# A change to a kernel

A Trainium2 kernel in raw Bass. Each change is traced through the code before it is run; then its result is given, and at the end why.

## The inputs

From the reference program:

~~~python
D_MODEL = 1024
BATCH = 1
SEQ = 512
DEPTH = 2
N_A_LAYERS = DEPTH // 2
N_B_LAYERS = DEPTH - N_A_LAYERS
EXPAND = 2
D_A = EXPAND * D_MODEL
POOL_WINDOWS = (2, 4, 8, 16)
N_POOL_GROUPS = len(POOL_WINDOWS)
POOL_GW = D_A // N_POOL_GROUPS
ATTN_PAIRS = ((128, 1), (512, 4), (2048, 16))
N_GROUPS = len(ATTN_PAIRS)
N_HEADS = 16
HEAD_DIM = D_MODEL // N_HEADS
D_B = N_HEADS * HEAD_DIM
BLK = 128
DN_ALPHA = (2 * DEPTH) ** 0.25
DN_BETA = (8 * DEPTH) ** -0.25
LN_EPS = 1e-5
NEG_INF = -1e30
DEPTH_2 = 1
MIX_W = 1024
CONV_K = 3
CONV_GROUPS = 8
HEAD_DIM_2 = 64
N_KV = 4
HPG = N_HEADS // N_KV
KV_W = N_KV * HEAD_DIM_2
L_CMP = 32
STRIDE_CMP = 16
CMP_HIDDEN = 128
L_SEL = 64
N_SEL_BLOCKS = 16
WINDOW = 512
Q_BLOCK = 16
CHUNK = 128
GM_GROUPS = 8
GM_GW = MIX_W // GM_GROUPS
N_BRANCH = 3
EPS = 1e-6
NEG = -1e30
A_OFF = 0
A_COLS = 4 * MIX_W
B_OFF = A_OFF + A_COLS
B_COLS = 2 * MIX_W + 6 * KV_W + 3 * N_HEADS
C_OFF = B_OFF + B_COLS
C_COLS = 3 * MIX_W
G_OFF = C_OFF + C_COLS
def setup_inputs(seed=0):
    out = dict(first_inputs(seed))
    for name, value in second_inputs(seed + 1).items():
        if name != "x":
            out[name + "_2"] = value
    for name, value in third_inputs(seed + 2).items():
        if name != "x":
            out[name + "_3"] = value
    return out
def setup_inputs(seed=0):
    import zlib
    import numpy as np
    out = dict(_drawn_inputs(seed))
    spreads = {}
    factors = {'norm2_w_3': 3.184}
    for name, (base, spread) in spreads.items():
        noise = np.random.default_rng([zlib.crc32(name.encode()), seed]).standard_normal(out[name].shape)
        drawn = base * np.exp(spread * noise) if base else spread * noise
        out[name] = __import__('jax').numpy.asarray(drawn.astype(out[name].dtype))
    for name, factor in factors.items():
        out[name] = (out[name] * factor).astype(out[name].dtype)
    return out
~~~

## The kernel

This version passes the check below. Parts that the changes do not touch are left out, as marked.

~~~python
import math
import numpy as np
import concourse.bass as bass
from concourse import mybir
from contextlib import ExitStack
F32 = mybir.dt.float32
F32R = mybir.dt.float32r
ACT = mybir.ActivationFunctionType
ALU = mybir.AluOpType
AX = mybir.AxisListType
P = 128
S = 512
D = 1024
KT = D // P
# ... lines 15 to 18 left out
NH, HD, NG = 16, 64, 3
# ... lines 20 to 23 left out
FT = 22
WINDOWS = (2, 4, 8, 16)
MASKED = 1e33
CTX = 256
CH = 128
# ... lines 29 to 51 left out
    at, out = 0, {}
# ... lines 53 to 95 left out
def build(nc, d, out_t):
# ... lines 97 to 99 left out
    with ctx:
# ... lines 101 to 114 left out
        def sem(name):
            phase_sems.append(nc.alloc_semaphore(name=name))
            return phase_sems[-1]
# ... lines 118 to 133 left out
        psum = ctx.enter_context(nc.psum_tensor("psum", [P, 8, S], F32))
# ... lines 135 to 143 left out
        def pcol(name, i=0):
            return par[:, PCOL[name] + i:PCOL[name] + i + 1]
        def ccol(name, i=0, n=1):
            return con[:, CCOL[name] + i:CCOL[name] + i + n]
        ident = ccol("identity", 0, P)
        mean_d = ccol("mean_d", 0, P)
        mean_h = ccol("mean_h", 0, P)
        w_in = [lasting(f"w_in{s}") for s in range(RING)]
        w_used = lasting("w_used")
        w_split = lasting("w_split")
# ... lines 154 to 157 left out
        bk_free = [lasting(f"bk_free{b}") for b in range(8)]
        bk_uses = [0] * 8
        split_no, split_tiles = {}, {}
# ... lines 161 to 163 left out
        def bank_take(pe, b):
            if bk_uses[b]:
                pe.wait_ge(bk_free[b], bk_uses[b])
            bk_uses[b] += 1
# ... lines 168 to 208 left out
        def halve_tiles(pool, t0, n):
            for t in range(t0, t0 + n):
# ... lines 211 to 215 left out
                if t == 0:
# ... lines 217 to 225 left out
                    pool.drain().then_inc(w_split, 1)
# ... lines 227 to 230 left out
                pool.drain().then_inc(w_split, 1)
        def parts_of(t, width=P):
            return (w.rearrange("p (b m) -> p b m", m=width) for w in (hi_part(t), lo_part(t)))
        def three(out, w_hi, w_lo, a_hi, a_lo, start, stop):
            nc.tensor.matmul(out, w_hi, a_hi, start=start, stop=False)
            nc.tensor.matmul(out, w_hi, a_lo, start=False, stop=False)
            return nc.tensor.matmul(out, w_lo, a_hi, start=False, stop=stop)
        def tile_columns(pe, t, bank, hi, lo, k0=0, n_k=KT, lo_sem=None, kept=None, midway=None,
                         ks=range(KT)):
            pe.wait_ge(w_split, split_no[t] + 1)
            w_hi, w_lo = parts_of(t)
# ... lines 242 to 254 left out
        def tiles_together(pe, jobs, hi, lo, lo_sem):
            parts = []
            for t, bank in jobs:
                pe.wait_ge(w_split, split_no[t] + 1)
# ... lines 259 to 273 left out
        def residual_norm(block, w0, per_out, a_hi, a_lo, a_sem, resid, z, h, h_hi, h_lo, sq0, scale_of,
# ... lines 275 to 284 left out
            power_in, var_in = sem(name + "power"), sem(name + "var")
# ... lines 286 to 310 left out
            def _(pe):
                def held_mean():
                    bank_take(pe, 4)
                    pe.wait_ge(held_in, 1)
                    nc.tensor.matmul(psum[:, 4], mean_d, st[:, 1], start=True, stop=True).then_inc(centre_in, 1)
                AHEAD = 3
                for m in range(KT):
                    midway = held_mean if m == KT - 2 else None
                    if m < begun:
                        if m == 0:
                            pe.wait_ge(a_sem, AHEAD)
                            tile_columns(pe, w0 + 1, out_bank(begun), a_hi, a_lo, ks=range(AHEAD))
                            pe.wait_ge(w_split, split_no[w0] + 1)
                            pe.wait_ge(a_sem, KT)
                        w_hi, w_lo = parts_of(w0)
# ... lines 326 to 340 left out
                nc.tensor.matmul(psum[:, 7], mean_d, z[:, KT - 1], start=False, stop=True).then_inc(shift_in, 1)
# ... lines 342 to 348 left out
                nc.tensor.matmul(psum[:, 5], mean_d, sq[(KT - 1) % 6], start=False, stop=True).then_inc(power_in, 1)
                stay_busy(pe, 6, 5 if square_next is None else 4)
            @block.vector
            def _(dve):
                def finish(m):
                    if before_finish is not None:
                        before_finish(dve, m)
                    if begun and m < begun - 1:
                        dve.wait_ge(rest_done, m + 1)
                    else:
                        dve.wait_ge(w_used, tiles_used(m))
                    if m < begun:
                        nc.vector.tensor_tensor(z[:, m], z[:, m], psum[:, m % 4], ALU.add).then_inc(bk_free[m % 4], 1)
                    else:
                        nc.vector.scalar_tensor_tensor(z[:, m], resid[:, m], ALPHA, psum[:, out_bank(m)],
                                                       ALU.mult, ALU.add).then_inc(bk_free[out_bank(m)], 1)
# ... lines 365 to 369 left out
                def scale(k):
                    nc.vector.scalar_tensor_tensor(z[:, k], z[:, k], scale_of(k), psum[:, 5], ALU.mult,
                                                   ALU.mult).then_inc(scaled_k, 1)
# ... lines 373 to 427 left out
            def _(act):
                def shifted(k):
                    nc.scalar.activation(h[:, k], z[:, k], ACT.Identity, bias=bias_of(k)).then_inc(h_late_in, 1)
                nc.scalar.preload_act_table_set(LN_EXP)
                for k in range(KT):
# ... lines 433 to 435 left out
                    nc.scalar.activation(sq[k % 6], z[:, k], ACT.Square).then_inc(squared, 1)
                act.wait_ge(shift_in, 1)
                nc.scalar.activation(shift_sq, psum[:, 7], ACT.Square).then_inc(shift_sq_in, 1)
# ... lines 439 to 441 left out
                nc.scalar.activation(psum[:, 5], st[:, 0], ACT.Exp, scale=-0.5).then_inc(rooted_s, 1)
                if square_next is None:
                    for k in range(KT):
                        act.wait_ge(scaled_k, k + 1)
                        nc.scalar.activation(h_hi[k], z[:, k], ACT.Identity, bias=bias_of(k)).then_inc(h_hi_in, 1)
# ... lines 447 to 466 left out
        def first_block(block):
# ... lines 468 to 526 left out
            def _(pe):
                w_hi, w_lo = parts_of(0)
# ... lines 529 to 532 left out
                for k in range(KT):
# ... lines 534 to 536 left out
                    elif k == 2:
                        pe.wait_ge(w_split, split_no[0] + 1)
# ... lines 539 to 610 left out
            def _(pe):
                for j in range(8):
                    t = C0 + j
                    pe.wait_ge(w_split, split_no[t] + 1)
                    w_hi, w_lo = parts_of(t)
# ... lines 616 to 706 left out
            def _(pe):
                for i in range(6):
                    g = i % 3
                    for q in range(4):
                        t = V0 + 4 * i + q
                        pe.wait_ge(w_split, split_no[t] + 1)
                        w_hi, w_lo = parts_of(t, S)
# ... lines 714 to 803 left out
            def evacuate(act, p, i):
# ... lines 805 to 810 left out
                else:
# ... lines 812 to 814 left out
                    nc.scalar.activation(out, src, ACT.Copy,
                                         scale=HD ** -0.5 if i < 3 else 1.0).then_inc(bk_free[b], 1)
# ... lines 817 to 837 left out
            def _(pe):
# ... lines 839 to 859 left out
                def output_begin(m, k):
                    w_hi, w_lo = parts_of(O0 + m)
                    b = 1 if m % 2 == 0 else 6
                    if k == 0:
                        pe.wait_ge(w_split, split_no[O0 + m] + 1)
# ... lines 865 to 1023 left out
            def pre_square(act, k, src, bias):
                if k >= 4:
                    act.wait_ge(pre_summed, k - 3)
                nc.scalar.activation(pre_sq[:, k % 4], src, ACT.Square, bias=bias).then_inc(pre_squared, 1)
# ... lines 1028 to 1032 left out
        def hybrid_block(block, squared, summed_k, x_in, x_late_in, shifted):
# ... lines 1034 to 1049 left out
            END = t
# ... lines 1051 to 1113 left out
            def _(pe):
# ... lines 1115 to 1123 left out
                for q in range(4):
                    w = at["v", q]
                    pe.wait_ge(w_split, split_no[w] + 1)
                    w_hi, w_lo = parts_of(w, S)
# ... lines 1128 to 1168 left out
            def _(act):
# ... lines 1170 to 1172 left out
                nc.scalar.activation(psum[:, 4], st[:, 0], ACT.Exp, scale=-0.5).then_inc(rooted_s, 1)
                for k in range(KT):
                    act.wait_ge(scaled_k, k + 1)
                    nc.scalar.activation(h_hi[k], h[:, k], ACT.Identity, bias=mod2[:, k:k + 1]).then_inc(h_hi_in, 1)
# ... lines 1177 to 1207 left out
                for i in range(2):
                    nc.scalar.activation(hid[i], psum[:, i, 0:4 * N_CMP], ACT.Silu,
                                         bias=hb[:, i:i + 1]).then_inc(bk_free[i], 1)
                act.drain().then_inc(hid_in, 1)
                act.wait_ge(w_used, at["q", 0] + 1)
                nc.scalar.activation(qt[:, 0], psum[:, 7], ACT.Copy, scale=HD ** -0.5).then_inc(bk_free[7], 1)
# ... lines 1214 to 1346 left out
            def _(act):
                def exp(n):
# ... lines 1349 to 1351 left out
                    for c, (lo, hi) in enumerate(((0, N_CMP), (32, 32 + w), (32 + w, 32 + 2 * w))):
                        nc.scalar.activation(score[b][:, lo:hi], score[b][:, lo:hi], ACT.Exp,
                                             bias=nmax[b][:, c:c + 1], accum_out=rsum[b][:, c:c + 1])
                    act.drain().then_inc(exp_done, 1)
                def evacuate(job):
# ... lines 1357 to 1363 left out
                    elif kind == "q":
                        nc.scalar.activation(qt[:, m % 2], psum[:, 7], ACT.Copy, scale=HD ** -0.5).then_inc(bk_free[7], 1)
# ... lines 1366 to 1530 left out
            o_sq, o_sum, o_root = sem("p_o_sq"), sem("p_o_sum"), sem("p_o_root")
# ... lines 1532 to 1552 left out
            def _(pe):
# ... lines 1554 to 1564 left out
                for job in post[1:]:
# ... lines 1566 to 1572 left out
                    elif kind == "gv":
                        q = m % 4
                        pe.wait_ge(w_split, split_no[at[job]] + 1)
                        w_hi, w_lo = parts_of(at[job], S)
# ... lines 1577 to 1598 left out
                    else:
# ... lines 1600 to 1604 left out
                        if m == 1:
                            pe.wait_ge(vec_added, 1)
                            nc.tensor.matmul(psum[:, 6, 0:CTX], mean_d, stc[:, 1], start=True, stop=True).then_inc(c_sum, 1)
                pe.wait_ge(o_sum, KT - 2)
                nc.tensor.matmul(psum[:, 7], mean_d, sto[:, 1], start=True, stop=False)
                pe.wait_ge(o_sq, KT)
                nc.tensor.matmul(psum[:, 7], mean_d, sqo[:, (KT - 1) % 2], start=False, stop=True).then_inc(o_mean, 1)
                for b in (4, 5, 6):
                    bk_uses[b] += 1
                for hd in range(N_CT // 2):
# ... lines 1615 to 1627 left out
                    for t in range(2):
                        w = CT0 + 2 * hd + t
                        pe.wait_ge(w_split, split_no[w] + 1)
                        w_hi, w_lo = parts_of(w)
# ... lines 1632 to 1651 left out
            def _(sp):
# ... lines 1653 to 1657 left out
                load_tiles(sp, t, END + N_CT + RING - t)
            @block.scalar
            def _(act):
# ... lines 1661 to 1672 left out
                def take(job):
# ... lines 1674 to 1679 left out
                    if kind in ("br0", "br1", "br2"):
# ... lines 1681 to 1685 left out
                        if kind == "br2":
# ... lines 1687 to 1692 left out
                            if m == KT - 1:
# ... lines 1694 to 1696 left out
                                for k in range(KT):
                                    nc.scalar.activation(sqc[:, k], ctx_h[:, k], ACT.Square).then_inc(c_sq, 1)
# ... lines 1699 to 1723 left out
                    elif kind == "u":
                        nc.scalar.activation(yg[:, m], psum[:, b], ACT.Gelu_apprx_tanh).then_inc(bk_free[b], 1)
                        act.drain().then_inc(u_in, 1)
                        if m == 1:
                            act.wait_ge(var_in, 1)
                            nc.scalar.activation(stats[:, 56:60], stats[:, 48:56].rearrange(
                                "p (j c) -> p j c", c=2)[:, :, 1], ACT.Sqrt, bias=ccol("eps"))
                            act.drain().then_inc(root_in, 1)
                    elif kind == "gz":
# ... lines 1733 to 1744 left out
                    elif kind == "g2":
                        nc.scalar.activation(sig2[:, m], psum[:, b], ACT.Sigmoid).then_inc(bk_free[b], 1)
                        act.drain().then_inc(g2_in, 1)
                    else:
                        if m >= 2:
                            act.wait_ge(o_sum, max(1, m - 2))
                        nc.scalar.activation(zo[:, m], psum[:, b], ACT.Copy)
                        nc.scalar.activation(sqo[:, m % 2], psum[:, b], ACT.Square).then_inc(bk_free[b], 1)
                        act.drain().then_inc(o_sq, 1)
                        if m == 1:
                            nc.scalar.preload_act_table_set(LN_EXP)
                            act.wait_ge(c_sum, 1)
                            nc.scalar.activation(stc[:, 0], psum[:, 6, 0:CTX], ACT.Ln, bias=ccol("eps"))
                            act.drain()
                            nc.scalar.activation(psum[:, 6, 0:CTX], stc[:, 0], ACT.Exp, scale=-0.5).then_inc(c_root, 1)
                            act.wait_ge(a_in, 1)
                        if 2 <= m < 6:
                            for k in (2 * m - 4, 2 * m - 3):
                                act.wait_ge(c_scaled, k + 1)
                                nc.scalar.activation(ctx_hi[k], ctx_h[:, k], ACT.Identity, scale=a1c[:, k:k + 1],
                                                     bias=mod3[:, k, 1:2])
                                nc.scalar.activation(ctx_h[:, k], ctx_h[:, k], ACT.Identity, scale=a1c[:, k:k + 1],
                                                     bias=mod3[:, k, 1:2])
# ... lines 1768 to 1775 left out
                nc.scalar.activation(sto[:, 0], psum[:, 7], ACT.Ln, bias=ccol("eps"))
                act.drain()
                nc.scalar.activation(psum[:, 7], sto[:, 0], ACT.Exp, scale=-0.5).then_inc(o_root, 1)
# ... lines 1779 to 1782 left out
                for k in range(KT):
# ... lines 1784 to 1792 left out
                    nc.scalar.activation(square, x[:, k], ACT.Square).then_inc(x_sq, 1)
                act.wait_ge(x_sum, KT - X_ADDED + 1)
                nc.scalar.activation(stx[:, 0], psum[:, 6], ACT.Ln, bias=ccol("eps"))
                act.drain()
                nc.scalar.activation(psum[:, 6], stx[:, 0], ACT.Exp, scale=-0.5).then_inc(x_root, 1)
                gate_out_c(0)
                gate_out_c(1)
                for k in range(KT):
                    act.wait_ge(x_scaled, k + 1)
                    nc.scalar.activation(n_hi[k], hn[:, k], ACT.Identity, scale=a1[:, k:k + 1],
                                         bias=mod3[:, k, 0:1])
                    nc.scalar.activation(hn[:, k], hn[:, k], ACT.Identity, scale=a1[:, k:k + 1],
                                         bias=mod3[:, k, 0:1])
# ... lines 1806 to 1809 left out
            def _(dve):
# ... lines 1811 to 1895 left out
                def add_o(m):
                    dve.wait_ge(o_sq, m + 1)
                    nc.vector.tensor_tensor(o_acc if m < KT - 2 else sto[:, 1], o_acc if m > 1 else sqo[:, 0],
                                            sqo[:, m % 2], ALU.add).then_inc(o_sum, 1)
# ... lines 1900 to 1917 left out
                dve.wait_ge(o_root, 1)
# ... lines 1919 to 1946 left out
            w_at[0] = END + N_CT
# ... lines 1948 to 1952 left out
        def recurrent_heads(block, hn, n_lo_in, kept_in):
# ... lines 1954 to 1957 left out
            END = H0 + 8 * KT
# ... lines 1959 to 1973 left out
            def _(sp):
                sp.wait_ge(kept_in, 32 * KEPT)
                load_tiles(sp, T0 + RING, END - T0)
# ... lines 1977 to 1991 left out
            def _(pe):
# ... lines 1993 to 2003 left out
                for job in mixed:
                    kind, i = job
                    t = at_x[job]
                    pe.wait_ge(w_split, split_no[t] + 1)
                    if kind == "c":
                        w_hi, w_lo = parts_of(t)
                        if i % 2 == 0:
                            bank_take(pe, 7)
                        for k in range(KT):
                            last = three(psum[:, 7, i % 2 * CTX:(i % 2 + 1) * CTX], w_hi[:, k], w_lo[:, k], ctx_hi[k],
                                         ctx_lo[k], k == 0, k == KT - 1)
                    else:
                        w_hi, w_lo = parts_of(t, S)
                        for kk in range(2):
# ... lines 2018 to 2020 left out
                            for j in range(6):
                                if k == 0:
                                    bank_take(pe, j)
                                at = slice(j % 4 * P, (j % 4 + 1) * P)
                                a_hi, a_lo = (n_hi[k][:, at], n_lo[k][:, at]) if j < 4 else (ctx_hi[k][:, at], ctx_lo[k][:, at])
                                nc.tensor.matmul(psum[:, j], a_hi, w_hi[:, kk], start=(k == 0), stop=False)
                                nc.tensor.matmul(psum[:, j], a_lo, w_hi[:, kk], start=False, stop=False)
                                last = nc.tensor.matmul(psum[:, j], a_hi, w_lo[:, kk], start=False,
# ... lines 2029 to 2033 left out
            def _(act):
                def inputs(hd):
# ... lines 2036 to 2039 left out
                    nc.scalar.activation(kc[hd % 2], src, ACT.Sigmoid, scale=-1.0)
                    act.drain().then_inc(ct_in, 1)
                def logs(hd):
                    act.wait_ge(ct_clip, hd + 1)
                    nc.scalar.activation(lc[hd % 2], lc[hd % 2], ACT.Ln).then_inc(ct_log, 1)
                def decays(hd):
# ... lines 2046 to 2049 left out
                    nc.scalar.activation(kcd[hd % 2][:, 1], rc[:, 1, 0:CTX], ACT.Exp)
                    nc.scalar.activation(kcd[hd % 2][:, 0], rc[:, 0, 1:CTX + 1], ACT.Exp, scale=-1.0,
                                         bias=rc[:, 0, CTX:CTX + 1])
# ... lines 2053 to 2072 left out
                for r in range(4):
                    strip = slice(32 * r, 32 * r + 32)
# ... lines 2075 to 2077 left out
                for p in range(KT // 2):
# ... lines 2079 to 2090 left out
                    elif p == 1:
                        gate_out_c(5)
                        keys(1)
                    elif p == 2:
# ... lines 2095 to 2165 left out
            def chunk(c):
                return slice(c * CH, (c + 1) * CH)
# ... lines 2168 to 2188 left out
            def squares(act, hd):
# ... lines 2190 to 2192 left out
                nc.scalar.activation(o_r, psum[:, 6], ACT.Square).then_inc(sq_done, 1)
            def root_log(act, hd):
                act.wait_ge(var_done, hd + 1)
                b = var_bank(hd)
                nc.scalar.activation(o_r, psum[:, b], ACT.Ln, bias=ccol("eps")).then_inc(bk_free[b], 1)
            def root_exp(act):
                act.drain()
                nc.scalar.activation(o_r, o_r, ACT.Exp, scale=-0.5).then_inc(rt_done, 1)
# ... lines 2201 to 2203 left out
            def head_out(dve, hd):
                dve.wait_ge(rt_done, hd + 1)
                dve.wait_ge(gate_in, hd + 1)
                nc.vector.scalar_tensor_tensor(yg[:, hd], psum[:, 6], pcol("gnorm_w"), o_r, ALU.mult,
# ... lines 2208 to 2211 left out
            def _(pe):
                def project_half(hd, part, half):
# ... lines 2214 to 2220 left out
                    for k in range(4 * half, 4 * half + 4):
                        w_hi, w_lo = (lo_part(u).rearrange("p (b m) -> p b m", m=P) for u in (t, t + 1))
                        last = three(psum[:, b], w_hi[:, k], w_lo[:, k], n_hi[k], n_lo[k], k == 0, k == KT - 1)
                    if half:
                        last.then_inc(w_used, n_t)
                def tail_half(i, half):
                    t, b = END + 2 * i, (0, 1, 0, 0)[i]
# ... lines 2228 to 2231 left out
                    w_hi, w_lo = (lo_part(u).rearrange("p (b m) -> p b m", m=P) for u in (t, t + 1))
                    for k in range(4 * half, 4 * half + 4):
                        last = three(psum[:, b], w_hi[:, k], w_lo[:, k], n_hi[k], n_lo[k], k == 0, k == KT - 1)
                    if half:
                        last.then_inc(w_used, 2)
                def level_strip(i, r):
                    key = slice(32 * r, 32 * r + 32)
# ... lines 2239 to 2242 left out
                    return key, slice(at, at + w)
# ... lines 2244 to 2309 left out
            def _(act):
                def gates(hd, part):
# ... lines 2312 to 2316 left out
                    nc.scalar.activation(k_s[t][:, hd % 2], psum[:, t], ACT.Sigmoid,
                                         scale=-1.0).then_inc(bk_free[t], 1)
                    if t:
                        act.drain().then_inc(front_in, 1)
                def logs(hd):
                    act.wait_ge(clipped, hd + 1)
                    nc.scalar.activation(lf, lf, ACT.Ln).then_inc(logged, 1)
                    if hd == 0:
                        act.wait_ge(ct_kv, 2)
                    for t in range(2):
                        nc.scalar.activation(keyed[t], k_s[t][:, hd % 2], ACT.Ln,
                                             bias=ccol("tiny")).then_inc(logged, 1)
# ... lines 2329 to 2339 left out
                def level_exp(s):
                    act.wait_ge(diff_done, s - s // NS + 1)
                    nc.scalar.activation(lev[(s + 1) % 3], lev[(s + 1) % 3], ACT.Exp).then_inc(exp_done, 1)
                def key_decays(hd):
# ... lines 2344 to 2348 left out
                    nc.scalar.activation(kd[:, 1], keyed[1], ACT.Exp)
                    for c in range(4):
                        nc.scalar.activation(kd[:, 0, chunk(c)], keyed[0][:, chunk(c)], ACT.Exp, scale=-1.0,
                                             bias=rf[:, c, CH - 1:CH])
                    nc.scalar.activation(e_end[:, 0:4], rf[:, :, CH - 1], ACT.Exp)
                    nc.scalar.activation(e_end[:, 4:8], total_b, ACT.Exp).then_inc(kd_done, 1)
                def query_decays(hd):
# ... lines 2356 to 2358 left out
                    nc.scalar.activation(qd[:, 0].rearrange("p (c n) -> p c n", n=CH), rf, ACT.Exp)
                    for c in range(4):
                        last = nc.scalar.activation(qd[:, 1, chunk(c)], rb[:, c], ACT.Exp, scale=-1.0,
                                                    bias=total_b[:, c:c + 1])
# ... lines 2363 to 2369 left out
                def copy_far(s):
# ... lines 2371 to 2376 left out
                    for r in range(n):
                        at = slice((r ^ 1) * w, ((r ^ 1) + 1) * w)
                        p = slice(r * w, (r + 1) * w)
# ... lines 2380 to 2383 left out
                def spread_near(hd):
                    act.wait_ge(bk_free[3], score_freed[NS * hd + NS - 1])
                    for r in range(4):
                        strip = slice(32 * r, 32 * r + 32)
# ... lines 2388 to 2391 left out
                def tail_sigmoid(i):
                    act.wait_ge(w_used, END + 4 * i + 2)
# ... lines 2394 to 2404 left out
                for hd in range(KT):
                    for i in range(NS):
# ... lines 2407 to 2419 left out
                        elif i + 2 >= NS and hd + 1 < KT:
# ... lines 2421 to 2443 left out
                        elif i in (2, 5):
                            tail_sigmoid(i // 3)
                        elif i == 4:
                            high(0)
                            high(1)
                        elif i == 7:
# ... lines 2450 to 2452 left out
            def _(dve):
# ... lines 2454 to 2511 left out
                def pick(s):
# ... lines 2513 to 2518 left out
                    elif hd >= 2:
# ... lines 2520 to 2553 left out
                for hd in range(KT):
                    for i in range(NS):
# ... lines 2556 to 2570 left out
                        elif i + 2 >= NS and hd + 1 < KT:
# ... lines 2572 to 2588 left out
            w_at[0] = END
            return head_done, out_done, b_in, y_hi_in, sig_b0, outputs, mean_square, squares, roots, head_out
        def recurrent_tail(block, mod, a2, head_done, out_done, b_in, y_hi_in, sig_b0, outputs, mean_square, squares,
# ... lines 2592 to 2623 left out
            D0 = U0 + 2 * FT
            END = D0 + FT
            to_split(T0 + 2 * KEPT_TAIL, END - T0 - 2 * KEPT_TAIL)
# ... lines 2627 to 2634 left out
            A_HI = ()
            y_lo_in = sem("t_y_lo")
            g_in, c_in = sem("t_g_in"), sem("t_c_in")
            glu_done, hg_done, conv_done = sem("t_glu_done"), sem("t_hg_done"), sem("t_conv_done")
            mean_done, squared = sem("t_mean_done"), sem("t_squared")
            rooted_s, scaled_k = sem("t_rooted"), sem("t_scaled")
            c_hi_in, c_lo_in = sem("t_c_hi"), sem("t_c_lo")
            mg_raw, mg_hi_in, mg_lo_in = sem("t_mg_raw"), sem("t_mg_hi"), sem("t_mg_lo")
            x_done, sq_done, sum_done = sem("t_x_done"), sem("t_sq_done"), sem("t_sum_done")
            sq_added, o_added = sem("t_sq_added"), sem("t_o_added")
            root2, scaled2 = sem("t_root2"), sem("t_scaled2")
            h_hi_in, h_lo_in = sem("t_h_hi"), sem("t_h_lo")
            grids_zero, u_in, u_used = sem("t_grids_zero"), sem("t_u_in"), sem("t_u_used")
            f_conv, f_gelu = sem("t_f_conv"), sem("t_f_gelu")
            gt_raw, gt_hi_in, gt_lo_in = sem("t_gt_raw"), sem("t_gt_hi"), sem("t_gt_lo")
# ... lines 2650 to 2655 stand in the diff
                    act.wait_ge(w_in[t % RING], 16 * (t // RING + 1))
                    act.wait_ge(w_used, split_tiles[i - NHI] + 1)
                    nc.scalar.activation(hi_part(t), ring[:, t % RING * 1024:(t % RING + 1) * 1024],
                                         ACT.Copy)
                    act.drain().then_inc(w_hi_in, 1)
            @block.sync
            def _(sp):
                load_tiles(sp, T0 + RING, END - T0 - RING)
            @block.gpsimd
            def _(pool):
                def side_sum(m, i):
                    if i == 1:
                        pool.wait_ge(product_in, m)
                    nc.gpsimd.tensor_tensor(side, side, side_parts[i], ALU.add)
                    pool.drain()
# ... lines 2671 to 2696 left out
                halve_tiles(pool, B0, END - B0)
            @block.tensor
            def _(pe):
                def mean(m):
# ... lines 2701 to 2706 left out
                    last = nc.tensor.matmul(psum[:, 6], mean_d, cv[:, m], start=(m % HELD == 0),
# ... lines 2708 to 2730 left out
                nc.tensor.matmul(psum[:, 7], mean_d, sq_sum, start=True, stop=False)
                pe.wait_ge(squared, KT)
                nc.tensor.matmul(psum[:, 7], mean_d, sq[:, (KT - 1) % 2], start=False, stop=True).then_inc(power_in, 1)
# ... lines 2734 to 2737 left out
            def _(act):
# ... lines 2739 to 2742 left out
                def sigmoid(job):
# ... lines 2744 to 2751 left out
                    elif kind == "g":
# ... lines 2753 to 2759 left out
                def square(k):
# ... lines 2761 to 2763 left out
                    nc.scalar.activation(sq[:, k % 2], cv[:, k], ACT.Square).then_inc(squared, 1)
                def products(m):
# ... lines 2766 to 2768 left out
                    for i in range(SIDE):
                        t = TAPS - SIDE + i
                        last = nc.scalar.activation(side_parts[i], upad[m % 3][:, t:t + S], ACT.Copy,
                                                    scale=pcol("cv_w", 8 * t + m))
                    last.then_inc(product_in, 1)
                for i in range(KEPT_TAIL, len(order) - 2):
# ... lines 2775 to 2780 left out
                    if i == 23:
                        act.wait_ge(mean_done, 1)
                        nc.scalar.activation(held, psum[:, 6], ACT.Copy, scale=-KT / HELD).then_inc(bk_free[6], 1)
# ... lines 2784 to 2790 left out
                nc.scalar.activation(sq[:, 0], psum[:, 6], ACT.Square).then_inc(squared, 1)
                act.wait_ge(var_in, 1)
                nc.scalar.activation(sq_sum, psum[:, 7], ACT.Ln, bias=ccol("eps"))
                act.drain()
                nc.scalar.activation(psum[:, 7], sq_sum, ACT.Exp, scale=-0.5).then_inc(rooted_s, 1)
                nc.scalar.activation(scratch[:, 0:1], ccol("eps"), ACT.Silu)
                for k in range(KT):
# ... lines 2798 to 2803 left out
                    nc.scalar.activation(y_hi[k], cv[:, k], ACT.Silu, scale=pcol("cv_ln_w", k),
                                         bias=pcol("cv_ln_b", k))
                    nc.scalar.activation(psum[:, (2, 5)[k % 2]], cv[:, k], ACT.Silu, scale=pcol("cv_ln_w", k),
                                         bias=pcol("cv_ln_b", k))
# ... lines 2808 to 2811 left out
            def _(dve):
# ... lines 2813 to 2838 left out
                def tap_w(t, m):
                    return pcol("cv_w", 8 * t + m)
                glu(0)
                for m in range(KT):
                    u = upad[m % 3]
                    acc = [psum[:, b] for b in acc_banks]
                    if m:
                        dve.wait_ge(side_done, m)
                        nc.vector.scalar_tensor_tensor(acc[0], u[:, 0:S], tap_w(0, m), side, ALU.mult, ALU.add)
                        nc.vector.tensor_scalar(acc[1], u[:, 1:1 + S], tap_w(1, m), pcol("cv_b", m), ALU.mult, ALU.add)
                    else:
                        nc.vector.tensor_scalar(acc[0], u[:, 0:S], tap_w(0, m), pcol("cv_b", m),
# ... lines 2851 to 2854 left out
                    for t in range(2, n_taps):
# ... lines 2856 to 2859 left out
                        elif m == 0 and t == 8:
# ... lines 2861 to 2863 left out
                        elif t == 10 and m + 1 < KT:
                            glu(m + 1)
                        elif t % 2 == 0:
# ... lines 2867 to 2912 left out
            def _(pe):
# ... lines 2914 to 2920 left out
                nc.tensor.matmul(psum[:, 7], mean_d, st2[:, 1], start=True, stop=False)
                pe.wait_ge(sq_done, KT)
                nc.tensor.matmul(psum[:, 7], mean_d, sq2[:, (KT - 1) % 2], start=False, stop=True).then_inc(sum_done, 1)
                stay_busy(pe, 1, 6)
            @block.vector
            def _(dve):
# ... lines 2927 to 2944 left out
                for m in range(KT):
# ... lines 2946 to 2950 left out
                    nc.vector.scalar_tensor_tensor(x[:, m], psum[:, m % 4], mod[:, 16 + m, 0:1], x[:, m],
# ... lines 2952 to 2954 left out
                def low2(k):
                    dve.wait_ge(h_hi_in, k + 1)
                    nc.vector.scalar_tensor_tensor(h_lo[k], h2[:, k], mod[:, 24 + k, 0:1], h_hi[k].bitcast(F32),
# ... lines 2958 to 2967 left out
            def _(act):
# ... lines 2969 to 2975 left out
                for m in range(KT):
# ... lines 2977 to 2979 left out
                    nc.scalar.activation(sq2[:, m % 2] if m else st2[:, 1], x[:, m], ACT.Square).then_inc(sq_done, 1)
                    high_of(act, O0 + m + NHI)
                act.wait_ge(sum_done, 1)
                nc.scalar.activation(st2[:, 0], psum[:, 7], ACT.Ln, bias=ccol("eps"))
                act.drain()
                nc.scalar.activation(psum[:, 7], st2[:, 0], ACT.Exp, scale=-0.5).then_inc(root2, 1)
                for k in range(KT):
                    act.wait_ge(scaled2, k + 1)
                    nc.scalar.activation(h_hi[k], h2[:, k], ACT.Identity, bias=mod[:, 24 + k, 0:1]).then_inc(h_hi_in, 1)
# ... lines 2989 to 2991 left out
            gt = tiles(46, FT)
            t_hi, t_lo = singles(24, FT), singles(46, FT)
# ... lines 2994 to 2998 left out
            def _(pe):
# ... lines 3000 to 3002 left out
                for f in range(1, FT):
# ... lines 3004 to 3006 left out
            def _(act):
                act.wait_ge(grids_zero, 1)
                def gelu(f):
                    act.wait_ge(f_conv, f + 1)
                    nc.scalar.activation(ge[:, f % 2], pre[:, f % 2], ACT.Gelu,
                                         bias=pcol("ffn_b", f)).then_inc(f_gelu, 1)
                def high(f):
# ... lines 3014 to 3016 left out
                    nc.scalar.activation(t_hi[f], gt[:, f], ACT.Copy).then_inc(gt_hi_in, 1)
                for f in range(FT):
# ... lines 3019 to 3032 left out
                gelu(FT - 1)
                high(FT - 2)
                high(FT - 1)
            @block.vector
            def _(dve):
                def conv(f):
                    dve.wait_ge(u_in, f + 1)
                    for t in range(9):
                        src = grid[f % 3][:, t // 3:t // 3 + GH, t % 3:t % 3 + GW]
                        w_t = pcol("ffn_w", FT * t + f)
# ... lines 3043 to 3057 left out
                    nc.vector.tensor_tensor(gt[:, f], ge[:, f % 2], psum[:, b], ALU.mult).then_inc(bk_free[b], 1)
                    dve.drain().then_inc(gt_raw, 1)
                def low(f):
                    dve.wait_ge(gt_hi_in, f + 1)
                    nc.vector.tensor_tensor(t_lo[f], gt[:, f], t_hi[f].bitcast(F32),
                                            ALU.subtract).then_inc(gt_lo_in, 1)
                for f in range(FT):
                    conv(f)
                    if f >= 1:
                        mul(f - 1)
                    if f >= 2:
                        low(f - 2)
                dve.sem_inc(bk_free[6], 1)
                dve.sem_inc(bk_free[7], 1)
                mul(FT - 1)
# ... lines 3073 to 3081 stand in the diff
                        t = D0 + i // KT
                        if m == 0:
                            pe.wait_ge(gt_lo_in, k + 1)
                        if i % KT == 0:
                            pe.wait_ge(w_split, split_no[t] + 1)
                        w_hi, w_lo = parts_of(t)
                        last = three(psum[:, m % 4], w_hi[:, i % KT], w_lo[:, i % KT], t_hi[k], t_lo[k],
# ... lines 3089 to 3102 stand in the diff
                        dve.drain().then_inc(o_added, 1)
                    dve.wait_ge(w_used, D0 + -(-(m + 1) * FT // KT))
# ... lines 3105 to 3148 stand in the diff
            mod = small[:, 88:184].rearrange("p (m i) -> p m i", i=2)
            a2 = small[:, 200:208]
            last = recurrent_heads(block, hn, n_lo_in, kept_in)
            recurrent_tail(block, mod, a2, *last)
        block = next_block()
        norm_sems = first_block(block)
        block, n_lo_in, kept_in = hybrid_block(block, *norm_sems)
        recurrent_block(block, n_lo_in, kept_in)
        stage.close()
def blocks(w):
    k, n = w.shape
    b = w.reshape(k // P, P, n // P, P).transpose(2, 0, 1, 3).reshape(-1, 8, P, P)
    return b.transpose(0, 2, 1, 3).reshape(-1, P, 1024)
def wide_blocks(w):
    k, n = w.shape
# ... lines 3164 to 3174 left out
def host(inp):
# ... lines 3176 to 3187 left out
        at = P * pr
# ... lines 3189 to 3244 left out
    ff = FT * P
# ... lines 3246 to 3252 left out
    for name, key in (("b_mod", "b_mod_3"), ("norm1_w", "norm1_w_3"), ("gnorm_w", "hg_gnorm_w_3"),
                      ("cv_w", "cv_dw_w_3"), ("cv_b", "cv_dw_b_3"), ("cv_ln_w", "cv_ln_w_3"),
                      ("cv_ln_b", "cv_ln_b_3"), ("norm2_w", "norm2_w_3"), ("ffn_w", "ffn_dw_w_3"),
                      ("ffn_b", "ffn_dw_b_3"), ("final_w", "final_norm_w_3")):
# ... lines 3257 to 3299 left out
def kernel(**inputs):
# ... lines 3301 to 3309 left out
    out_t = nc.dram_tensor("out_t", (D, S), F32, kind="ExternalOutput").ap()
    build(nc, d, out_t)
    r = run_bass_kernel_spmd(nc, [arrays], core_ids=[0])
    return np.ascontiguousarray(r.results[0]["out_t"].T)[None]
~~~

## The check

Each version is built for the chip and then run in the instruction-level simulator with its race detector on. The run must end, and the outputs must be finite and agree with the reference within bounds. A version can fail by a data race, a semaphore race, a deadlock, NaN or inf, wrong values, a read of memory that it has not written, or a refusal by the build. The simulator fills memory that was never written with NaN and refuses most reads of bytes that still belong to an earlier tile.

## Change 1, to the kernel above

~~~diff
--- before.py
+++ after.py
@@ -2650,6 +2650,7 @@
             o_done, o_sq, o_sum, o_root = sem("t_o_done"), sem("t_o_sq"), sem("t_o_sum"), sem("t_o_root")
             o_scaled, o_ready, o_ready2, stored = (sem("t_o_scaled"), sem("t_o_ready"), sem("t_o_ready2"),
                                                    sem("t_stored"))
+            o_half, o_weighed = sem("t_o_half"), sem("t_o_weighed")
             def high_of(act, t):
                 if t in A_HI:
                     i = split_no[t]
@@ -3073,9 +3074,26 @@
                 low(FT - 2)
                 low(FT - 1)
             sq3, st3 = tiles(8, 2), tiles(10, 2)
+            CUT = S // 2
+            last_at = [slice(0, CUT), slice(CUT, S)]
+            last_banks, power_banks, root_banks = (3, 4), (7, 6), (5, 2)
             @block.tensor
             def _(pe):
-                for m in range(KT):
+                def power(c):
+                    bank_take(pe, power_banks[c])
+                    if c == 0:
+                        bank_take(pe, root_banks[0])
+                        bank_take(pe, root_banks[1])
+                        pe.wait_ge(o_added, KT - 2)
+                        nc.tensor.matmul(psum[:, power_banks[c], last_at[c]], mean_d, st3[:, 1, last_at[c]],
+                                         start=True, stop=True).then_inc(o_sum, 1)
+                        return
+                    nc.tensor.matmul(psum[:, power_banks[c], last_at[c]], mean_d, st3[:, 1, last_at[c]],
+                                     start=True, stop=False)
+                    pe.wait_ge(o_sq, KT + 1)
+                    nc.tensor.matmul(psum[:, power_banks[c], last_at[c]], mean_d, sq3[:, 1, last_at[c]],
+                                     start=False, stop=True).then_inc(o_sum, 1)
+                for m in range(KT - 1):
                     bank_take(pe, m % 4)
                     for k in range(FT):
                         i = m * FT + k
@@ -3089,14 +3107,39 @@
                                      k == 0, k == FT - 1)
                         if i % KT == KT - 1:
                             last.then_inc(w_used, 1)
-                bank_take(pe, 7)
-                pe.wait_ge(o_added, KT - 2)
-                nc.tensor.matmul(psum[:, 7], mean_d, st3[:, 1], start=True, stop=False)
-                pe.wait_ge(o_sq, KT)
-                nc.tensor.matmul(psum[:, 7], mean_d, sq3[:, (KT - 1) % 2], start=False, stop=True).then_inc(o_sum, 1)
+                for c in range(2):
+                    bank_take(pe, last_banks[c])
+                    for k in range(FT):
+                        i = (KT - 1) * FT + k
+                        t = D0 + i // KT
+                        if c == 0 and i % KT == 0:
+                            pe.wait_ge(w_split, split_no[t] + 1)
+                        w_hi, w_lo = parts_of(t)
+                        last = three(psum[:, last_banks[c], last_at[c]], w_hi[:, i % KT], w_lo[:, i % KT],
+                                     t_hi[k][:, last_at[c]], t_lo[k][:, last_at[c]], k == 0, k == FT - 1)
+                        if c == 1 and k == 9:
+                            power(0)
+                        if c == 1 and i % KT == KT - 1:
+                            last.then_inc(w_used, 1)
+                        elif k == FT - 1:
+                            last.then_inc(o_half, 1)
+                power(1)
             @block.vector
             def _(dve):
-                for m in range(KT):
+                def scale(m, c):
+                    nc.vector.tensor_tensor(x[:, m, last_at[c]], x[:, m, last_at[c]],
+                                            psum[:, root_banks[c], last_at[c]], ALU.mult)
+                    dve.drain().then_inc(o_ready, 1)
+                def finish(c):
+                    if c == 0:
+                        dve.wait_ge(o_half, 1)
+                    else:
+                        dve.wait_ge(w_used, END)
+                    nc.vector.scalar_tensor_tensor(x[:, KT - 1, last_at[c]], psum[:, last_banks[c], last_at[c]],
+                                                   mod[:, 40 + KT - 1, 0:1], x[:, KT - 1, last_at[c]],
+                                                   ALU.mult, ALU.add).then_inc(bk_free[last_banks[c]], 1)
+                    dve.drain().then_inc(o_done, 1)
+                for m in range(KT - 1):
                     if m >= 2:
                         dve.wait_ge(o_sq, m)
                         nc.vector.tensor_tensor(st3[:, 1], st3[:, 1], sq3[:, (m - 1) % 2], ALU.add)
@@ -3105,44 +3148,67 @@
                     nc.vector.scalar_tensor_tensor(x[:, m], psum[:, m % 4], mod[:, 40 + m, 0:1], x[:, m],
                                                    ALU.mult, ALU.add).then_inc(bk_free[m % 4], 1)
                     dve.drain().then_inc(o_done, 1)
+                dve.wait_ge(o_sq, KT - 1)
+                nc.vector.tensor_tensor(st3[:, 1], st3[:, 1], sq3[:, 0], ALU.add)
+                finish(0)
+                dve.wait_ge(o_sq, KT)
+                nc.vector.tensor_tensor(st3[:, 1, last_at[0]], st3[:, 1, last_at[0]], sq3[:, 1, last_at[0]], ALU.add)
+                dve.drain().then_inc(o_added, 1)
                 dve.wait_ge(o_root, 1)
-                dve.wait_ge(o_sq, KT + 1)
-                for m in range(5):
-                    nc.vector.tensor_tensor(x[:, m], x[:, m], st3[:, 1], ALU.mult)
-                    dve.drain().then_inc(o_ready, 1)
+                dve.wait_ge(o_weighed, 1)
+                for m in range(KT):
+                    scale(m, 0)
+                finish(1)
+                dve.wait_ge(o_root, 2)
+                dve.wait_ge(o_weighed, 2)
+                for m in range(6):
+                    scale((KT - 1, 0, 1, 2, 3, 4)[m], 1)
             @block.scalar
             def _(act):
+                def root(c, out):
+                    return nc.scalar.activation(out, st3[:, 0, last_at[c]], ACT.Exp, scale=-0.5)
                 for m in range(FT):
                     high_of(act, D0 + m)
                 nc.scalar.preload_act_table_set(LN_EXP)
-                for m in range(KT):
+                for m in range(KT - 1):
                     act.wait_ge(o_done, m + 1)
                     if m >= 3:
                         act.wait_ge(o_added, m - 2)
                     nc.scalar.activation(sq3[:, m % 2] if m else st3[:, 1], x[:, m], ACT.Square).then_inc(o_sq, 1)
                     nc.scalar.activation(x[:, m], x[:, m], ACT.Copy, scale=pcol("final_w", m))
-                act.drain().then_inc(o_sq, 1)
-                act.wait_ge(o_sum, 1)
-                nc.scalar.activation(st3[:, 0], psum[:, 7], ACT.Ln, bias=ccol("eps"))
-                act.drain()
-                nc.scalar.activation(st3[:, 1], st3[:, 0], ACT.Exp, scale=-0.5).then_inc(o_root, 1)
-                act.drain().then_inc(o_scaled, 1)
+                for c in range(2):
+                    act.wait_ge(o_done, KT + c)
+                    at = last_at[c]
+                    nc.scalar.activation(sq3[:, 1, at], x[:, KT - 1, at], ACT.Square).then_inc(o_sq, 1)
+                    nc.scalar.activation(x[:, KT - 1, at], x[:, KT - 1, at], ACT.Copy, scale=pcol("final_w", KT - 1))
+                    act.drain().then_inc(o_weighed, 1)
+                    act.wait_ge(o_sum, c + 1)
+                    nc.scalar.activation(st3[:, 0, at], psum[:, power_banks[c], at], ACT.Ln,
+                                         bias=ccol("eps")).then_inc(bk_free[power_banks[c]], 1)
+                    act.drain()
+                    root(c, psum[:, root_banks[c], at]).then_inc(o_root, 1)
+                root(1, st3[:, 1, last_at[1]]).then_inc(o_scaled, 1)
             @block.gpsimd
             def _(pool):
                 pool.wait_ge(o_scaled, 1)
-                pool.wait_ge(o_sq, KT + 1)
-                for m in range(5, KT):
-                    nc.gpsimd.tensor_tensor(x[:, m], x[:, m], st3[:, 1], ALU.mult)
+                pool.wait_ge(o_weighed, 2)
+                for m in (5, 6):
+                    nc.gpsimd.tensor_tensor(x[:, m, last_at[1]], x[:, m, last_at[1]], st3[:, 1, last_at[1]], ALU.mult)
                     pool.drain().then_inc(o_ready2, 1)
             @block.sync
             def _(sp):
-                for m in (0, 1, 5, 2, 3, 6, 4, 7):
-                    if m < 5:
-                        sp.wait_ge(o_ready, m + 1)
+                def store(m, c):
+                    sp.dma_start(out_t[m * P:(m + 1) * P, last_at[c]], x[:, m, last_at[c]]).then_inc(stored, 16)
+                for m in range(KT):
+                    sp.wait_ge(o_ready, m + 1)
+                    store(m, 0)
+                for m in (7, 0, 1, 5, 2, 3, 6, 4):
+                    if m in (5, 6):
+                        sp.wait_ge(o_ready2, m - 4)
                     else:
-                        sp.wait_ge(o_ready2, m - 4)
-                    sp.dma_start(out_t[m * P:(m + 1) * P], x[:, m]).then_inc(stored, 16)
-                sp.wait_ge(stored, 16 * KT)
+                        sp.wait_ge(o_ready, KT + (m + 2 if m < 5 else 1))
+                    store(m, 1)
+                sp.wait_ge(stored, 32 * KT)
             w_at[0] = END
         def recurrent_block(block, n_lo_in, kept_in):
             hn = tiles(8, KT)
~~~

### Trace

1. The diff in order.
 - Semaphores `o_half` and `o_weighed` are added.
 - `CUT = 256` gives `last_at` = columns 0:256 and 256:512, `last_banks` (3,4), `power_banks` (7,6), `root_banks` (5,2).
 - PE: the main loop shrinks to m = 0..6. Output tile 7 runs in two column passes, with `power(0)` inside pass 1 at k = 9 and `power(1)` after it.
 - DVE: new `scale` and `finish`, and the square sums are moved.
 - ACT: the last square, weighting, Ln and Exp run per half; roots go to PSUM banks 5 and 2, plus an SBUF copy of the second.
 - Pool: scales m = 5, 6, second half only.
 - SP: sixteen half stores, final wait 256.

2. Weight counts. Tile 7 covers i = 154..175. In pass 0, i = 154 lies in tile D0+19, whose split was awaited at i = 152 under m = 6. i = 160 and 168 wait for D0+20 and D0+21. Pass 1 reuses these three without waiting. `w_used` rises only when `c == 1 and i % KT == KT - 1`, at i = 159, 167, 175 (k = 5, 13, 21), to D0+20, D0+21, D0+22 = END. In pass 0 at k = 21 the `elif` raises `o_half` once. In pass 1 at k = 21 the first branch takes it, so `o_half` stays 1.

3. Does m = 6 on DVE block the power step? Its wait is D0 + ceil(154/8) = D0+20, now met only at pass 1, k = 5. `power(0)` comes at k = 9 and takes bank 2, which m = 6 frees. Because 5 < 9, the increment is issued before PE stops. Pass 0 needs bank 3, last used by m = 3, whose wait is D0+11. No cycle here.

4. Can three tiles stay resident? Before pass 0 ends, `w_used` stands at D0+19, while the split of D0+21 must be finished. That needs at least three split slots. The slot count and the waits of `halve_tiles` are in left-out lines. `A_HI = ()` makes the ACT copies no-ops, so only the pool matters. This remains a residual risk, with no printed fault.

5. The stop at k = 9. `power(0)` waits for `o_added` >= 6. DVE adds at m = 2..6 give 5. The sixth needs `o_sq` >= 8, which needs ACT pass c = 0, which needs `o_done` >= 8: seven from the loop and one from `finish(0)`, behind `o_half`. All sources precede k = 9. ACT then waits for `o_sum` 1, which `power(0)` gives. DVE waits for `o_root` 1 and `o_weighed` 1, both ACT c = 0. It then reaches `finish(1)`, waiting for END, which PE reaches without further need of DVE. ACT c = 1 waits for `o_done` 9, raises `o_sq` to 9, and `power(1)` passes. The chain closes.

6. Sum of squares. Square 0 goes directly to `st3[:, 1]`. Loop turns m = 2..6 add squares 1..5. The next line adds square 6 from `sq3[:, 0]` after `o_sq` >= 7. The first half of square 7 is added before `power(0)`; the second half enters by the accumulating matmul from `sq3[:, 1, last_at[1]]`. Each square counts once in each half.

7. Is a same-engine read stale? The add of square 6 has no drain of its own, but `finish(0)` ends in `dve.drain()` before `st3` is read again. PE reads the second half of `st3` after `o_added` 6, attached to a later drain, so it is covered. On ACT, Ln to `st3[:, 0, at]` is followed by `act.drain()` before either Exp.

8. Reuse of `sq3`. ACT writes half 0 of `sq3[:, 1]` after `o_done` 8; DVE read square 5 there in turn m = 6, before `o_done` 7. ACT m = 6 overwrites slot 0 after `o_added` 4, the turn m = 5 that consumed square 4. Both are ordered. The write of `st3[:, 1, last_at[1]]` comes after `o_sum` 2, carried by the last power matmul. The Trainium skill's TensorE page says matmuls complete in program order, so the earlier read is finished as well.

9. PSUM banks. While PE fills bank 4, DVE reads bank 2, then bank 3, then bank 5, and ACT reads 7 and writes 5: different banks. DVE reads bank 4 only at END. Afterwards PE writes 6, ACT reads 6 after `o_sum` 2 and writes 2, and DVE reads 2 after `o_root` 2. The old reader of bank 2 was DVE m = 6, before `o_done` 7. Does `start=True` of `power(0)` damage the open group? The skill's PSUM page limits the clearing to the bank written, 7, while the open group is in 4.

10. Bank accounting. `bank_take` on 4, 5 and 6 is new in this stage. The FFN gives back 6 and 7 by `dve.sem_inc`, after `mul` with a drain. The takes and frees of 4 and 5 in the FFN are left out. Unfreed 5 and 2 at the end have no later taker.

11. The x tile. ACT weights tiles 0..6 in full before the drain giving `o_weighed` 1, and the half of tile 7 too. `scale(m, 0)` waits for that. `finish(1)` reads the second half of tile 7, which ACT has not weighted yet, so the residual is right. After `o_weighed` 2 DVE scales (7,0,1,2,3,4) and Pool 5, 6: eight halves in all, with disjoint bytes. Pool reads `st3` after `o_scaled`, in SBUF only, as its rule demands.

12. Stores. `o_ready` reaches 8 for half 0. For half 1 the values are 9 for m = 7 and 10..14 for m = 0..4; SP waits `KT + 1` = 9 and `KT + m + 2` = 10..14. `o_ready2` 1, 2 match m = 5, 6. Sixteen DMAs at 16 give 256 = `32 * KT`, and only the total is awaited.

13. Operands. The matmul output and moving operand are both 256 columns wide, with unchanged stationary blocks. Every PSUM half read is the half written: 3 with 0:256, 4 with 256:512, 7 with 0:256, 6 with 256:512, 5 with 0:256, 2 with 256:512. DVE takes a single PSUM input each time. Two more semaphores are small growth; the total cannot be formed.

14. Weighing. The riskiest new access is the use of bank 2 as root storage together with delayed `w_used`. It closes through k = 5 coming before `power(0)` at k = 9. Residual doubt lies in the split slots and in left-out bank counts. The forecast is that the version passes.

Verdict before the run: it passes the check (chance of passing: 84 in 100).

### Result

The version passed the check. It also gave the right result on a Trainium2 chip.

## Why change 1 passed

A near version deadlocked:

~~~text
DeadlockException: Deadlock detected!
simulate(): machine quiescent with 41 timeline(s) still parked — deadlock:
  core 0 I-29873: parked on SemWait { wait: SyncWait { sync_type: semaphore, id: 233, ant_name: Some("t_o_added"), wait_mode: sem_ge_imm, wait_value: Some(7), wait_reg: None }, receive_overhead_ns: 29 }
  core 0 I-298
~~~

From that version to this one:

~~~diff
--- before.py
+++ after.py
@@ -3085,5 +3085,5 @@
                         bank_take(pe, root_banks[0])
                         bank_take(pe, root_banks[1])
-                        pe.wait_ge(o_added, KT - 1)
+                        pe.wait_ge(o_added, KT - 2)
                         nc.tensor.matmul(psum[:, power_banks[c], last_at[c]], mean_d, st3[:, 1, last_at[c]],
                                          start=True, stop=True).then_inc(o_sum, 1)
~~~

The easiest place to break is the count of `t_o_added`. In the DVE loop `for m in range(KT - 1)`, the add under `if m >= 2` and its `dve.drain().then_inc(o_added, 1)` run for m = 2..6, five times. Square 6 is then added from `sq3[:, 0]` with no increment of its own. The half add of square 7 is followed by the sixth and last `dve.drain().then_inc(o_added, 1)`. `pe.wait_ge(o_added, KT - 2)` asks for exactly 6. That last increment follows both late adds, so half 0 of `st3[:, 1]` is complete when the matmul reads it.

The near version asked for `KT - 1` = 7. Its message shows a wait on `t_o_added` with value 7, which nothing can meet; the instruction is likely the PE wait in `power(0)`. PE then never issues k = 10..21 of the second pass, `w_used` stays short of END and `o_sum` stays 0. ACT therefore never gives `o_root`, and DVE, Pool and SP park behind it.

At 6 the chain closes: every source of the sixth increment is issued before k = 9. That includes `w_used` at D0+20, which rises at k = 5 and which DVE needs for m = 6. The rule comes from the code: a wait may ask for no more than the increments that can come before it.

The trace in hindsight. The forecast was right. Step 5 decided it: five loop increments plus one make 6, and each source comes before k = 9. Step 3 supplied the order k = 5 before k = 9. Step 14 called bank 2 with the delayed `w_used` the riskiest place, while the near version broke on the `o_added` count that step 5 had closed. Steps 4 and 10 rested on left-out lines: the split slots of `halve_tiles` and the earlier takes and frees of banks 4 and 5. The pass settles that neither blocks the run, and the chip run gave the right result. The printed lines alone do not give either count.

To carry over. When a loop is shortened and its last trip rewritten by halves, recount every increment of each semaphore against the highest wait on it, and check that each source of the last increment is issued before the in-order engine reaches that wait.
